# A change to a kernel

A Trainium2 kernel in raw Bass. Each change is traced through the code before it is run; then its result is given, and at the end why.

## The inputs

From the reference program:

~~~python
D_MODEL = 2048
BATCH = 1
SEQ = 1024
DEPTH = 2
CHUNK = 64
WINDOW = 128
WINDOW_CHUNKS = WINDOW // CHUNK
HEAD_DIM = 64
N_Q_HEADS = 16
N_KV_HEADS = 2
Q_PER_KV = N_Q_HEADS // N_KV_HEADS
D_ATTN = N_Q_HEADS * HEAD_DIM
D_KV = N_KV_HEADS * HEAD_DIM
D_RNN = 1024
N_RNN_BLOCKS = 16
RNN_BLOCK = D_RNN // N_RNN_BLOCKS
D_MIX = D_ATTN + D_RNN
D_IN = D_ATTN + 2 * D_KV + D_ATTN + D_RNN + D_RNN
CONV_WIDTH = 4
LRU_C = 8.0
ROPE_THETA = 10000.0
EPS = 1e-6
NEG_INF = -1e30
kernel_name = "hymba_swa_sink_rglru_hybrid"
_drawn_inputs = setup_inputs
def setup_inputs(seed: int = 0) -> dict:
    key = jax.random.key(seed)
    ks = jax.random.split(key, 16)
    f32 = jnp.float32
    x = jax.random.normal(ks[0], (BATCH, SEQ, D_MODEL), f32)
    norm_gain = 1.0 + 0.01 * jax.random.normal(ks[1], (DEPTH, D_MODEL), f32)
    w_in = jax.random.normal(ks[2], (DEPTH, D_MODEL, D_IN), f32) * D_MODEL ** -0.5
    conv_w = jax.random.normal(ks[3], (DEPTH, CONV_WIDTH, D_RNN), f32) * CONV_WIDTH ** -0.5
    conv_b = 0.01 * jax.random.normal(ks[4], (DEPTH, D_RNN), f32)
    w_rgate = jax.random.normal(ks[5], (DEPTH, N_RNN_BLOCKS, RNN_BLOCK, RNN_BLOCK), f32) * RNN_BLOCK ** -0.5
    b_rgate = 0.01 * jax.random.normal(ks[6], (DEPTH, D_RNN), f32)
    w_igate = jax.random.normal(ks[7], (DEPTH, N_RNN_BLOCKS, RNN_BLOCK, RNN_BLOCK), f32) * RNN_BLOCK ** -0.5
    b_igate = 0.01 * jax.random.normal(ks[8], (DEPTH, D_RNN), f32)
    a_c = jax.random.uniform(ks[9], (DEPTH, D_RNN), f32, minval=0.9, maxval=0.999)
    a0 = a_c ** (1.0 / LRU_C)
    lru_param = jnp.log(a0) - jnp.log1p(-a0)
    sinks = jax.random.normal(ks[10], (DEPTH, N_Q_HEADS), f32)
    w_out = jax.random.normal(ks[11], (DEPTH, D_MIX, D_MODEL), f32) * D_MIX ** -0.5
    final_gain = 1.0 + 0.01 * jax.random.normal(ks[12], (D_MODEL,), f32)
    return {"x": x, "norm_gain": norm_gain, "w_in": w_in, "conv_w": conv_w, "conv_b": conv_b,
            "w_rgate": w_rgate, "b_rgate": b_rgate, "w_igate": w_igate, "b_igate": b_igate,
            "lru_param": lru_param, "sinks": sinks, "w_out": w_out, "final_gain": final_gain}
def setup_inputs(seed=0):
    import zlib
    import numpy as np
    out = dict(_drawn_inputs(seed))
    spreads = {}
    factors = {'norm_gain': 8.0,
     'b_rgate': 8.0,
     'b_igate': 8.0,
     'sinks': 8.0,
     'final_gain': 33.621,
     'conv_b': 3.488}
    for name, (base, spread) in spreads.items():
        noise = np.random.default_rng([zlib.crc32(name.encode()), seed]).standard_normal(out[name].shape)
        drawn = base * np.exp(spread * noise) if base else spread * noise
        out[name] = __import__('jax').numpy.asarray(drawn.astype(out[name].dtype))
    for name, factor in factors.items():
        out[name] = (out[name] * factor).astype(out[name].dtype)
    return out
~~~

## The kernel

This version passes the check below. Parts that the changes do not touch are left out, as marked.

~~~python
from contextlib import ExitStack
import numpy as np
import concourse.bass as bass
from concourse import mybir
F32 = mybir.dt.float32
F32R = mybir.dt.float32r
ALU = mybir.AluOpType
ACT = mybir.ActivationFunctionType
AX_X = mybir.AxisListType.X
P = 128
DEPTH = 2
D = 2048
SEQ = 1024
TOK = 512
HALVES = SEQ // TOK
HD = 64
CH = 64
NCH = TOK // CH
KT = D // P
AT = 8
RT = 8
NKV = 2
TPK = AT // NKV
CW = 4
GW = 256
KU = 2
UPG = KT // KU
PG = 17
# ... lines 29 to 39 stand in the diff
O0 = PG * UPG
TILES = 2 * (PG + OG)
# ... lines 42 to 46 left out
X_EARLY = 8
# ... lines 48 to 51 left out
SS = (9, 2)
# ... lines 53 to 55 left out
NB = NCH * NKV
# ... lines 57 to 60 left out
XQ = 166
XS = O0 + (OG - 1) * UPG + 1
# ... lines 63 to 66 left out
C_GAIN, C_SINK, C_CW, C_CB, C_BR, C_BI, C_LAM, NPAR = 0, 16, 24, 56, 64, 72, 80, 88
def build(nc, xt, w, gates, par, fgain, cossin, ident, out):
    with ExitStack() as ctx:
        def sb(name, shape, dt=F32):
            return ctx.enter_context(nc.sbuf_tensor(name, [P, *shape], dt))
        def sem(name):
            return ctx.enter_context(nc.semaphore(name))
        operand = sb("operand", [KT, 2, TOK], F32R)
        x = sb("x", [KT, TOK])
        mixed = sb("mixed", [KT, TOK])
        q = sb("q", [AT, TOK])
        wraw = sb("wraw", [RING, KU * GW])
        wcut = sb("wcut", [RING, 2, KU * GW], F32R)
        kpad = sb("kpad", [2 * NKV, CH + TOK])
        vfeat = sb("vfeat", [CH + TOK])
        vtok = sb("vtok", [NCH, P])
        tab = sb("tab", [2, TOK])
        xcut = sb("xcut", [2, TOK], F32R)
        rstd = sb("rstd", [TOK])
# ... lines 86 to 90 left out
        xc = sb("xc", [TOK])
        sqr = sb("sqr", [2, TOK])
        mu = sb("mu", [TOK])
        acc = sb("acc", [TOK])
        gw = sb("gw", [GRING, 2, HD])
        gwcut = sb("gwcut", [2, 2, P], F32R)
# ... lines 97 to 100 left out
        pars = sb("pars", [DEPTH, NPAR])
        fg = sb("fg", [KT])
        idn = sb("idn", [P])
        ones = sb("ones", [P])
        mask = sb("mask", [CH])
        eps = sb("eps", [2])
        stat = sb("stat", [4, TPK])
# ... lines 108 to 113 stand in the diff
        ps_v = ctx.enter_context(nc.psum_tensor("ps_v", [P, TPK, CH], F32))
# ... lines 115 to 122 stand in the diff
        out_done = sem("out_done")
        out_done_p = sem("out_done_p")
        unit_done = sem("unit_done")
        ss_done = sem("ss_done")
# ... lines 127 to 131 left out
        w_hi = sem("w_hi")
# ... lines 133 to 135 left out
        sq_done = sem("sq_done")
        gained = sem("gained")
        early_sq = sem("early_sq")
        root_done = sem("root_done")
# ... lines 140 to 152 left out
        w_lo = sem("w_lo")
        op_lo = sem("op_lo")
# ... lines 155 to 158 left out
        rstd_done = sem("rstd_done")
# ... lines 160 to 168 left out
        scan_done = sem("scan_done")
        mixed_done = sem("mixed_done")
        out_ready = sem("out_ready")
# ... lines 172 to 180 stand in the diff
        def at_evac(h, l, t):
            return h * (DEPTH * TILES) + (l * TILES + t + 5)
        def at_op(h, l, mix, k):
            return h * (DEPTH * 2 * KT) + (l * 2 * KT + mix * KT + k + 1)
        def at_acc(h, n):
            return h * (3 * KT - X_EARLY - 2) + (n - X_EARLY)
        def at_sq(h, n):
            return h * (3 * KT - X_EARLY) + (n - X_EARLY)
        def bank_of(l, tile):
# ... lines 190 to 281 stand in the diff
                        for n, (a, b) in enumerate(((0, 0), (0, 1), (1, 0))):
                            if (kk, m, n) == (KU - 1, 1, 2) and s + 1 < SLOTS and STREAM[s + 1][1] == 0:
                                pe.wait_ge(evac, h * (DEPTH * TILES) + (l * TILES + 2 * STREAM[s + 1][0] + 2))
                            last = pe.matmul(bank[:, :], wcut[:, u % RING, a, c:c + P], operand[:, k, b, :],
                                             start=(k == 0 and n == 0), stop=(k == KT - 1 and n == 2))
# ... lines 287 to 292 stand in the diff
            def last_sum_of_squares(h):
                pe.wait_ge(acc_done, at_acc(h, KT * (DEPTH + 1) - 2))
                pe.wait_ge(pt_done, per_layer(h, DEPTH - 1, NB, NB))
                pe.matmul(ps_ss, ones[:, :], acc[:, :], start=True, stop=False)
                for k in (KT - 2, KT - 1):
                    pe.wait_ge(sq_done, at_sq(h, KT * DEPTH + k + 1))
                    last = pe.matmul(ps_ss, ones[:, :], sqr[:, k % 2, :], start=False, stop=k == KT - 1)
                last.then_inc(ss_done, 1)
# ... lines 301 to 332 left out
            def values(h, l, b):
                kv, c = b // NCH, b % NCH
                pe.wait_ge(pt_done, per_layer(h, l, NB, b + 1))
                if b > 0:
                    pe.wait_ge(attn_done, per_layer(h, l, NB, b))
# ... lines 338 to 341 left out
            def gate(h, l, j, which):
# ... lines 343 to 349 left out
                    pe.wait_ge(r_done, per_layer(h, l, RT, j + 1))
                for i, (a, b) in enumerate(((0, 0), (0, 1), (1, 0))):
# ... lines 352 to 361 stand in the diff
                            v_transposes(h, l, (s - VT_TR) // 2)
                        for b in range(NB):
# ... lines 364 to 367 left out
                        if s in S0:
                            scores(h, l, S0.index(s))
# ... lines 370 to 389 stand in the diff
                               scale=pars[:, gain, C_GAIN + k:C_GAIN + k + 1]).then_inc(op_hi, 1)
            def mixed_hi(h, l, k):
                n = GATES.index(("ga", k) if k < AT else ("gr", k - AT))
                act.wait_ge(mixed_done, per_layer(h, l, KT, n + 1))
                act.wait_ge(unit_done, at_unit(h, l, O0 - UPG + k // KU))
                act.activation(operand[:, k, 0, :], mixed[:, k, :], ACT.Copy).then_inc(op_hi, 1)
# ... lines 396 to 402 stand in the diff
                    act.wait_ge(acc_done, at_acc(h, i - 1))
                if k < 2 and n > 0:
# ... lines 405 to 416 stand in the diff
                to = gt[:, :] if k == 0 else gy[:, k % 2, :]
# ... lines 418 to 426 stand in the diff
                    act.wait_ge(k_done, per_layer(h, l, 5, 4))
                if n > 1:
                    act.wait_ge(q_done, per_layer(h, l, AT, n - 1) + 1)
                for quad in range(4):
                    src, dst = 32 * quad, 32 * (quad ^ 1)
                    act.activation(gy[dst:dst + 32, 1, :], bank_of(l, tile)[src:src + 32, :],
                                   ACT.Copy).then_inc(shift_done, 1)
            def key_cross(h, l):
                act.wait_ge(k_done, per_layer(h, l, 5, 4))
                for kv in range(NKV):
                    a, b = HD * kv, HD * (1 - kv)
                    act.activation(kpad[b:b + HD, NKV * kv + 1 - kv, :],
                                   kpad[a:a + HD, NKV * kv + kv, :], ACT.Copy).then_inc(cross_done, 1)
            def v_copy(h, l, i):
                act.wait_ge(vt_done, per_layer(h, l, 2, i + 1) + 1)
                act.activation(vtok[:, 4 * i:4 * i + 4, :], ps_t[:, :, :], ACT.Copy, scale=0.5).then_inc(vtok_done, 1)
# ... lines 443 to 447 left out
            def exponent(h, l, b):
# ... lines 449 to 452 left out
                for t in range(TPK):
                    act.activation(prob[:, t, :], ps_s[:, t, :], ACT.Exp, scale=HD ** -0.5,
                                   bias=stat[:, 1, t:t + 1], accum_out=stat[:, 3, t:t + 1]).then_inc(exp_done, 1)
# ... lines 456 to 472 left out
            def conv_hi(h, l, j):
                act.wait_ge(conv_done, per_layer(h, l, RT, j + 1))
                act.wait_ge(g_done, per_layer(h, l, 2 * RT, 2 * j) + 2 * GRING)
                act.activation(xcut[:, 0, :], xc[:, :], ACT.Copy).then_inc(xc_hi, 1)
            def rnn_r(h, l, j):
# ... lines 478 to 480 left out
                act.activation(r_in, ps_g[:, :], ACT.Tanh, scale=0.5,
                               bias=pars[:, l, C_BR + j:C_BR + j + 1]).then_inc(r_done, 1)
            def rnn_i(h, l, j):
                act.wait_ge(g_done, per_layer(h, l, 2 * RT, 2 * j + 2) + 2 * GRING)
                if j > 0:
                    act.wait_ge(scan_done, per_layer(h, l, RT, j))
                act.activation(i_in, ps_g[:, :], ACT.Tanh, scale=0.5,
# ... lines 488 to 493 stand in the diff
                act.activation(r_in, acc[:, :], ACT.Square).then_inc(a_done, 1)
# ... lines 495 to 522 stand in the diff
                        if l == 0 and s > 0 and s % 2 == 0 and X_EARLY + s <= KT:
                            for k in (X_EARLY + s - 2, X_EARLY + s - 1):
                                square(h, 0, k)
# ... lines 526 to 561 left out
                            if s == R0[j] + 6:
                                rnn_a(h, l, j)
# ... lines 564 to 588 stand in the diff
            dve.sem_inc(q_done, 1)
            dve.sem_inc(gw_lo, 2 * GRING)
            dve.memset(mask[:, :], NEG).then_inc(dve_set, 1)
            dve.memset(eps[:, :], EPS).then_inc(dve_set, 1)
# ... lines 593 to 608 stand in the diff
                dve.wait_ge(op_hi, at_op(h, l, 0, k))
                src, gain = (x if l == 1 else mixed), l % DEPTH
                dve.scalar_tensor_tensor(operand[:, k, 1, :], src[:, k, :], pars[:, gain, C_GAIN + k:C_GAIN + k + 1],
                                         operand[:, k, 0, :].bitcast(F32), ALU.mult, ALU.subtract).then_inc(op_lo, 1)
            def mixed_lo(h, l, k):
                dve.wait_ge(op_hi, at_op(h, l, 1, k))
                dve.tensor_tensor(operand[:, k, 1, :], mixed[:, k, :], operand[:, k, 0, :].bitcast(F32),
                                  ALU.subtract).then_inc(op_lo, 1)
            def add_square(h, n, k):
                i = n * KT + k
# ... lines 619 to 624 stand in the diff
                    ins = dve.tensor_copy(acc[:, :], sqr[:, 0, :])
                else:
                    dve.wait_ge(acc_done, at_acc(h, i))
                    ins = dve.tensor_tensor(acc[:, :], acc[:, :], sqr[:, k % 2, :], ALU.add)
                ins.then_inc(acc_done, 1)
            def add_early_square(h, k):
                dve.wait_ge(early_sq, h * X_EARLY + (X_EARLY + k + 1))
                if k > 1:
                    dve.wait_ge(early_acc, h * (X_EARLY - 1) + (X_EARLY - 1 + k - 1))
# ... lines 634 to 645 stand in the diff
                dve.tensor_tensor(gy[:, 1, :], gy[:, 1, :], tab[:, 1, :], ALU.mult).then_inc(evac, 1)
                dve.wait_ge(evac, at_evac(h, l, tile))
            def group_done(h, l, tile):
                dve.wait_ge(unit_done, at_unit(h, l, STREAM.index((tile // 2, UPG - 1))))
            def keys(h, l):
                group_done(h, l, EV_K)
                rope(h, l, 0, EV_K)
                dve.wait_ge(s_done, per_layer(h, l, NB, 1))
                for kv in range(NKV):
                    a = HD * kv
                    dve.tensor_copy(kpad[a:a + HD, NKV * kv + kv, 0:CH], khist[a:a + HD, l, :]).then_inc(k_done, 1)
                    dve.tensor_tensor(kpad[a:a + HD, NKV * kv + kv, CH:CH + TOK], gy[a:a + HD, 0, :],
                                      gy[a:a + HD, 1, :], ALU.add).then_inc(k_done, 1)
# ... lines 659 to 675 left out
            def gate_in(h, l, n):
                tile = tile_of(*GATES[n])
                group_done(h, l, tile)
                dve.tensor_tensor(gy[:, n % 2, :], bank_of(l, tile)[:, :], rstd[:, :], ALU.mult).then_inc(evac, 1)
            def silu(h, l, n):
                dve.wait_ge(gt_done, per_layer(h, l, KT, n + 1))
                dve.scalar_tensor_tensor(gy[:, n % 2, :], gt[:, :], 1.0, gy[:, n % 2, :],
                                         ALU.add, ALU.mult).then_inc(gate_done, 1)
            def gated(h, l, n):
                what, t = GATES[n]
                dve.wait_ge(gate_done, per_layer(h, l, KT, n + 1))
                if what == "ga":
                    dve.wait_ge(attn_done, per_layer(h, l, NB, NCH * (t // TPK + 1)))
                else:
                    dve.wait_ge(scan_done, per_layer(h, l, RT, t + 1))
                k = t if what == "ga" else AT + t
                dve.tensor_tensor(mixed[:, k, :], mixed[:, k, :], gy[:, n % 2, :], ALU.mult).then_inc(mixed_done, 1)
# ... lines 693 to 710 stand in the diff
            def conv(h, l, j):
                group_done(h, l, tile_of("xr", j))
                dve.tensor_copy(xr[:, 0:CW - 1], chist[:, l, j, :])
                dve.tensor_tensor(xr[:, CW - 1:], bank_of(l, tile_of("xr", j))[:, :], rstd[:, :], ALU.mult).then_inc(evac, 1)
                dve.wait_ge(evac, at_evac(h, l, tile_of("xr", j)))
                dve.tensor_copy(chist[:, l, j, :], xr[:, TOK:TOK + CW - 1])
            def taps(h, l, j, part):
                for c in (0, 1) if part == 0 else range(2, CW):
                    wc = pars[:, l, C_CW + CW * j + c:C_CW + CW * j + c + 1]
# ... lines 720 to 728 stand in the diff
                n = l * RT + j
                dve.wait_ge(gw_hi, h * (2 * DEPTH * RT) + (2 * n + 2))
                for a in (0, HD):
                    dve.tensor_tensor(gwcut[a:a + HD, 1, :, a:a + HD], gw[a:a + HD, n % GRING, :, :],
                                      gwcut[a:a + HD, 0, :, a:a + HD].bitcast(F32),
                                      ALU.subtract).then_inc(gw_lo, 1)
            def conv_lo(h, l, j):
                dve.wait_ge(xc_hi, per_layer(h, l, RT, j + 1))
                dve.tensor_tensor(xcut[:, 1, :], xc[:, :], xcut[:, 0, :].bitcast(F32),
                                  ALU.subtract).then_inc(xc_lo, 1)
            def lru_z(h, l, j):
                dve.wait_ge(r_done, per_layer(h, l, RT, j + 1))
# ... lines 741 to 753 stand in the diff
                dve.tensor_copy(hlast[:, l, j:j + 1], mixed[:, AT + j, TOK - 1:TOK])
            def residual(h, l, t):
                if l == 0 and t == 0:
                    dve.wait_ge(xres_in, h * 16 + 16)
                group_done(h, l, tile_of("o", t))
                dve.tensor_tensor(x[:, t, :], bank_of(l, tile_of("o", t))[:, :], x[:, t, :], ALU.add).then_inc(evac, 1)
            setup = [1]
            def then(ins):
# ... lines 762 to 767 stand in the diff
            then(dve.reciprocal(f, f))
            then(dve.tensor_tensor(f, f, e, ALU.mult))
            then(dve.tensor_tensor(f2, f, f, ALU.mult))
# ... lines 771 to 783 stand in the diff
            then(dve.tensor_scalar(decay4[:, :, :], pos, 4.0, None, ALU.mult))
            sinks = pars[:, :, C_SINK:C_SINK + AT]
            biases = pars[:, :, C_BR:C_BR + 2 * RT]
            dve.tensor_scalar(sinks, sinks, HD ** 0.5, None, ALU.mult).then_inc(dve_set, 1)
            dve.tensor_scalar(biases, biases, 0.5, None, ALU.mult).then_inc(dve_set, 1)
            dve.wait_ge(dve_set, 4)
# ... lines 790 to 808 stand in the diff
                            for t in (KT - 2, KT - 1):
                                add_square(h, 1, t)
                            for k in (KT - 2, KT - 1):
                                x_lo(h, 1, k)
# ... lines 813 to 852 left out
                            conv_lo(h, l, R0.index(s - 2))
# ... lines 854 to 862 stand in the diff
                                residual(h, l, 2 * g)
                                residual(h, l, 2 * g + 1)
# ... lines 865 to 881 stand in the diff
    d = np.arange(P) % HD
    cos = np.cos(ang)[:, d % 32].T
    sin = np.sin(ang)[:, d % 32].T * np.where(d < 32, -1.0, 1.0)[:, None]
    both = np.stack([cos, sin]).astype(np.float32)
    return np.ascontiguousarray(both.reshape(2, P, HALVES, TOK).transpose(0, 2, 1, 3))
def kernel(x, norm_gain, w_in, conv_w, conv_b, w_rgate, b_rgate, w_igate, b_igate,
# ... lines 888 to 890 left out
    def arr(a):
        return np.asarray(a)
    def tiles(a):
# ... lines 894 to 900 stand in the diff
    source = [first[GROUPS[g][0]] + GROUPS[g][1] for g, _ in STREAM]
    w = np.concatenate([wi, wo], axis=1)[:, source, [j for _, j in STREAM]]
    w = w.reshape(DEPTH, SLOTS, P, KU * GW)
    gates = np.stack([arr(w_rgate), arr(w_igate)], axis=3).reshape(DEPTH, RT, P, 2, HD)
    sink = np.repeat(arr(sinks).reshape(DEPTH, AT, 2), HD, axis=2).transpose(2, 0, 1)
    cw = tiles(conv_w).transpose(0, 1, 3, 2).reshape(P, DEPTH, RT * CW)
    par = np.concatenate([tiles(norm_gain), sink, cw, tiles(conv_b), tiles(b_rgate), tiles(b_igate),
                          tiles(lru_param)], axis=2)
    arrays = {"xt": xt, "w": w, "gates": gates, "par": par, "fgain": tiles(final_gain),
              "cossin": rope_tables(), "ident": np.eye(P, dtype=np.float32)}
# ... lines 911 to 919 left out
~~~

## The check

Each version is built for the chip and then run in the instruction-level simulator with its race detector on. The run must end, and the outputs must be finite and agree with the reference within bounds. A version can fail by a data race, a semaphore race, a deadlock, NaN or inf, wrong values, a read of memory that it has not written, or a refusal by the build. The simulator fills memory that was never written with NaN and refuses most reads of bytes that still belong to an earlier tile.

## Change 1, to the kernel above

~~~diff
--- before.py
+++ after.py
@@ -29,11 +29,15 @@
 OG = 8
 SLOTS = (PG + OG) * UPG
 UNITS = DEPTH * SLOTS
+TOTAL = HALVES * UNITS
 RING = 4
 AHEAD = RING - 1
 OUT_P = 5
-STORES = ((5, 6), (0, 1), (6, 8), (1, 3), (8, 11))
-STORES_P = ((3, 5), (11, 14), (14, 16))
+STORES = ((5, 7), (9, 11), (13, 15))
+STORES_S = ((7, 9), (11, 13), (15, 16))
+STORES_P = ((0, 3), (3, 5))
+STORES_W = ((0, 4), (4, 8), (8, 12), (12, 16))
+LAST = HALVES - 1
 GRING = 2
 EPS = 1e-6
 NEG = -1e30
@@ -108,6 +112,7 @@
         sp = sb("sp", [6, DEPTH, RT])
         decay4 = sb("decay4", [DEPTH, RT])
         r_in, i_in = sqr[:, 0, :], sqr[:, 1, :]
+        rout = mu
         proj = [ctx.enter_context(nc.psum_tensor(f"proj{i}", [P, TOK], F32)) for i in range(4)]
         ps_s = ctx.enter_context(nc.psum_tensor("ps_s", [P, TPK, P], F32))
         ps_t = ctx.enter_context(nc.psum_tensor("ps_t", [P, TPK, P], F32))
@@ -115,8 +120,9 @@
         ps_g = ctx.enter_context(nc.psum_tensor("ps_g", [P, TOK], F32))
         ps_ss = ps_t[:, :, :].rearrange("p a b -> p (a b)")
         w_in = [sem(f"w_in{i}") for i in range(RING)]
+        pars_in = sem("pars_in")
         par_in = sem("par_in")
-        x_in = [sem(f"x_in{i}") for i in range(KT // 2)]
+        x_in = [sem(f"x_in{i}") for i in range(KT // 2 + 1)]
         xres_in = sem("xres_in")
         tab_in = sem("tab_in")
         gw_in = [sem(f"gw_in{i}") for i in range(GRING)]
@@ -172,9 +178,9 @@
         dve_set = sem("dve_set")
         step = sem("step")
         pool_set = sem("pool_set")
-        x_free = sem("x_free")
         out_pool = sem("out_pool")
-        rstd_free = sem("rstd_free")
+        rout_done = sem("rout_done")
+        out_done_s = sem("out_done_s")
         block = ctx.enter_context(nc.Block())
         def at_unit(h, l, s):
             return h * UNITS + (l * SLOTS + s + 1)
@@ -190,92 +196,87 @@
             return proj[2 * ((l * (PG + OG) + tile // 2) % 2) + tile % 2]
         def per_layer(h, l, count, n):
             return h * (DEPTH * count) + (l * count + n)
+        def x_sem(k):
+            return x_in[KT // 2] if k == 1 else x_in[k // 2]
         @block.sync
         def _(sp_):
-            def first_load(i):
-                sp_.dma_start(mixed[:, 2 * i:2 * i + 2, :], xt[0, :, 2 * i:2 * i + 2, :]).then_inc(x_in[i], 16)
-            for dst, src in ((pars[:, :, :], par), (fg[:, :], fgain), (idn[:, :], ident)):
-                sp_.dma_start(dst, src).then_inc(par_in, 16)
-            for u in range(RING):
-                if u % 2 == 0:
-                    first_load(u // 2)
+            def x_load(h, i):
+                if i == 0:
+                    for k in range(2):
+                        sp_.dma_start(mixed[:, k, :], xt[h, :, k, :]).then_inc(x_sem(k), 16)
+                else:
+                    sp_.dma_start(mixed[:, 2 * i:2 * i + 2, :], xt[h, :, 2 * i:2 * i + 2, :]).then_inc(x_in[i], 16)
+            sp_.dma_start(mixed[:, 0, :], xt[0, :, 0, :]).then_inc(x_sem(0), 16)
+            sp_.dma_start(wraw[:, 0, :], w[0, 0]).then_inc(w_in[0], 16)
+            sp_.dma_start(mixed[:, 1, :], xt[0, :, 1, :]).then_inc(x_sem(1), 16)
+            sp_.dma_start(wraw[:, 1, :], w[0, 1]).then_inc(w_in[1], 16)
+            x_load(0, 1)
+            for u in (2, 3):
                 sp_.dma_start(wraw[:, u, :], w[0, u]).then_inc(w_in[u], 16)
-            for i in range(RING // 2, KT // 2):
-                first_load(i)
-            with sp_.Fori(0, HALVES) as h:
+            for i in range(2, KT // 2):
+                x_load(0, i)
+            for h in range(HALVES):
                 for l in range(DEPTH):
                     for s in range(SLOTS):
-                        u = l * SLOTS + s
-                        sp_.wait_ge(w_lo, h * UNITS + (u + 1))
-                        ahead = (u + RING) % UNITS
-                        sp_.dma_start(wraw[:, u % RING, :],
-                                      w[ahead // SLOTS, ahead % SLOTS]).then_inc(w_in[u % RING], 16)
+                        u = h * UNITS + l * SLOTS + s
+                        if u + RING < TOTAL:
+                            sp_.wait_ge(w_lo, u + 1)
+                            ahead = (u + RING) % UNITS
+                            sp_.dma_start(wraw[:, u % RING, :],
+                                          w[ahead // SLOTS, ahead % SLOTS]).then_inc(w_in[u % RING], 16)
                         if l == 0 and s in (4, TAB_LD):
                             sp_.wait_ge(q_done, per_layer(h, s // TAB_LD, AT, 1))
                             sp_.dma_start(tab[:, 0, :], cossin[0, h]).then_inc(tab_in, 16)
                             sp_.dma_start(tab[:, 1, :], cossin[1, h]).then_inc(tab_in, 16)
                         if l == 0 and s == 60:
-                            sp_.wait_ge(x_free, h + 1)
+                            if h > 0:
+                                sp_.wait_ge(out_done_p, 16 * len(STORES_W) * h)
                             sp_.dma_start(x[:, :, :], xt[h]).then_inc(xres_in, 16)
                         if s + 8 in R0:
                             j = R0.index(s + 8)
                             n = l * RT + j
                             sp_.wait_ge(gw_lo, h * (2 * DEPTH * RT) + (2 * n + 2))
                             sp_.dma_start(gw[:, n % GRING, :, :], gates[l, j]).then_inc(gw_in[n % GRING], 16)
-                        if l == 1 and s == O0 + 12:
+                        if l == 1 and s == O0 + 12 and h < LAST:
                             sp_.wait_ge(op_lo, at_op(h, 1, 1, KT - 1))
                             for i in range(KT // 2):
-                                sp_.dma_start(mixed[:, 2 * i:2 * i + 2, :],
-                                              xt[h + 1, :, 2 * i:2 * i + 2, :]).then_inc(x_in[i], 16)
-            for i in range(KT // 2):
-                sp_.wait_ge(x_in[i], 16 * (HALVES + 1))
-            for i in range(RING):
-                sp_.wait_ge(w_in[i], 16 * (HALVES * UNITS // RING + 1))
+                                x_load(h + 1, i)
+            for a, b in STORES_S:
+                sp_.wait_ge(out_ready, b - OUT_P)
+                sp_.dma_start(out[LAST, :, a:b, :], x[:, a:b, :]).then_inc(out_done_s, 16)
+            sp_.wait_ge(out_done_s, 16 * len(STORES_S))
         @block.gpsimd
         def _(pool):
-            pool.sem_inc(x_free, 1)
-            pool.sem_inc(rstd_free, 1)
-            pool.memset(kpad[:, :, :], 0.0).then_inc(pool_set, 1)
+            pool.memset(gwcut[:, :, :, :].bitcast(F32), 0.0).then_inc(pool_set, 1)
+            pool.memset(ones[:, :], 1.0).then_inc(pool_set, 1)
             pool.memset(khist[:, :, :], 0.0).then_inc(pool_set, 1)
             pool.memset(vhist[:, :, :], 0.0).then_inc(pool_set, 1)
-            pool.memset(gwcut[:, :, :, :].bitcast(F32), 0.0).then_inc(pool_set, 1)
-            pool.memset(ones[:, :], 1.0).then_inc(pool_set, 1)
+            pool.memset(kpad[:, :, :], 0.0).then_inc(pool_set, 1)
             pool.wait_ge(pool_set, 5)
-            with pool.Fori(0, HALVES) as h:
-                pool.wait_ge(gained, h * OUT_P + OUT_P)
-                pool.wait_ge(rstd_done, h * 3 + 3)
-                for k in range(OUT_P):
-                    pool.tensor_tensor(x[:, k, :], x[:, k, :], rstd[:, :], ALU.mult).then_inc(out_pool, 1)
-                pool.wait_ge(out_pool, h * OUT_P + OUT_P)
-                pool.sem_inc(rstd_free, 1)
-                for a, b in STORES_P:
-                    if b > OUT_P:
-                        pool.wait_ge(out_ready, h * (KT - OUT_P) + (b - OUT_P))
+            for h in range(HALVES):
+                pool.wait_ge(rout_done, h + 1)
+                pool.wait_ge(gained, h * KT + KT)
+                for k in range(OUT_P if h == LAST else KT):
+                    pool.tensor_tensor(x[:, k, :], x[:, k, :], rout[:, :], ALU.mult).then_inc(out_pool, 1)
+                for a, b in STORES_P if h == LAST else STORES_W:
+                    pool.wait_ge(out_pool, h * KT + b)
                     pool.dma_start(out[h, :, a:b, :], x[:, a:b, :]).then_inc(out_done_p, 16)
-                pool.wait_ge(out_done, (h * 16 + 16) * len(STORES))
-                pool.wait_ge(out_done_p, (h * 16 + 16) * len(STORES_P))
-                pool.sem_inc(x_free, 1)
-            pool.wait_ge(out_done, 16 * HALVES * len(STORES))
-            pool.wait_ge(out_done_p, 16 * HALVES * len(STORES_P))
+            pool.wait_ge(out_done_p, 16 * (LAST * len(STORES_W) + len(STORES_P)))
         @block.tensor
         def _(pe):
             pe.sem_inc(s_done, 1)
             pe.sem_inc(vt_done, 1)
             pe.sem_inc(g_done, 2 * GRING)
-            pe.wait_ge(par_in, 48)
-            pe.wait_ge(pool_set, 5)
             def unit(h, l, s):
                 u = l * SLOTS + s
                 g, j = STREAM[s]
                 if s == 0:
                     pe.wait_ge(evac, h * (DEPTH * TILES) + (l * TILES + 2))
                 pe.wait_ge(w_lo, h * UNITS + (u + 1))
-                if g == 0:
-                    pe.wait_ge(op_lo, at_op(h, l, 0, KU * j + KU - 1))
-                if g == PG:
-                    pe.wait_ge(op_lo, at_op(h, l, 1, KU * j + KU - 1))
                 for kk in range(KU):
                     k = KU * j + kk
+                    if g in (0, PG):
+                        pe.wait_ge(op_lo, at_op(h, l, g // PG, k))
                     for m in range(2):
                         bank = proj[2 * ((l * (PG + OG) + g) % 2) + m]
                         c = kk * GW + m * P
@@ -287,6 +288,9 @@
                 last.then_inc(unit_done, 1)
             def sum_of_squares(h, n):
                 pe.wait_ge(acc_done, at_acc(h, KT * (n + 1)))
+                if h == 0 and n == 0:
+                    pe.wait_ge(par_in, 32)
+                    pe.wait_ge(pool_set, 5)
                 if n:
                     pe.wait_ge(pt_done, per_layer(h, n - 1, NB, NB))
                 pe.matmul(ps_ss, ones[:, :], acc[:, :], start=True, stop=True).then_inc(ss_done, 1)
@@ -352,10 +356,12 @@
                     last = pe.matmul(ps_g[:, :], gwcut[:, a, which, :], xcut[:, b, :],
                                      start=i == 0, stop=i == 2)
                 last.then_inc(g_done, 1)
-            with pe.Fori(0, HALVES) as h:
+            for h in range(HALVES):
                 for l in range(DEPTH):
                     for s in range(SLOTS):
                         unit(h, l, s)
+                        if h > 0 and l == 0 and s == 1:
+                            last_sum_of_squares(h - 1)
                         if s == SS[l]:
                             sum_of_squares(h, l)
                         if s in (VT_TR, VT_TR + 2):
@@ -370,20 +376,20 @@
                         for j in range(RT):
                             if s in (R0[j] + 3, R0[j] + 4):
                                 gate(h, l, j, s - R0[j] - 3)
-                last_sum_of_squares(h)
+            last_sum_of_squares(LAST)
         @block.scalar
         def _(act):
-            def weight_hi(h, u):
-                act.wait_ge(w_in[u % RING], h * (16 * UNITS // RING) + 16 * (u // RING + 1))
+            def weight_hi(u):
+                act.wait_ge(w_in[u % RING], 16 * (u // RING + 1))
                 if u >= RING:
-                    act.wait_ge(unit_done, h * UNITS + (u - RING + 1))
+                    act.wait_ge(unit_done, u - RING + 1)
                 act.activation(wcut[:, u % RING, 0, :], wraw[:, u % RING, :], ACT.Copy).then_inc(w_hi, 1)
             def x_hi(h, l, k):
                 if l == 1:
                     act.wait_ge(evac, at_evac(h, 0, tile_of("o", k)))
                 else:
-                    act.wait_ge(x_in[k // 2], h * 16 + (16 if l == 0 else 32))
-                if l > 0 and not isinstance(h, int):
+                    act.wait_ge(x_sem(k), 16 * (h + l // DEPTH + 1))
+                if l > 0 and h >= 0:
                     act.wait_ge(unit_done, at_unit(h, l - 1, SLOTS - UPG + k // KU))
                 src, gain = (x if l == 1 else mixed), l % DEPTH
                 act.activation(operand[:, k, 0, :], src[:, k, :], ACT.Copy,
@@ -396,7 +402,9 @@
             def square(h, n, k):
                 i = n * KT + k
                 if n == 0:
-                    act.wait_ge(x_in[k // 2], h * 16 + 16)
+                    act.wait_ge(x_sem(k), 16 * (h + 1))
+                    if h > 0 and k == X_EARLY:
+                        act.wait_ge(ss_done, 3 * h)
                 else:
                     act.wait_ge(evac, at_evac(h, n - 1, tile_of("o", k)))
                 if i >= X_EARLY + 2:
@@ -405,12 +413,12 @@
                     act.wait_ge(scan_done, per_layer(h, n - 1, RT, RT))
                 src = mixed if n == 0 else x
                 act.activation(sqr[:, k % 2, :], src[:, k, :], ACT.Square).then_inc(sq_done, 1)
-                if n == DEPTH and k < OUT_P:
-                    act.wait_ge(sq_done, at_sq(h, i + 1))
-                    act.activation(x[:, k, :], x[:, k, :], ACT.Copy, scale=fg[:, k:k + 1]).then_inc(gained, 1)
+            def gain(h, k):
+                act.wait_ge(sq_done, at_sq(h, DEPTH * KT + k + 1))
+                act.activation(x[:, k, :], x[:, k, :], ACT.Copy, scale=fg[:, k:k + 1]).then_inc(gained, 1)
             def early_square(h, k):
-                act.wait_ge(x_in[k // 2], h * 16 + 32)
-                if k == 0 and not isinstance(h, int):
+                act.wait_ge(x_sem(k), 16 * (h + 2))
+                if k == 0 and h >= 0:
                     act.wait_ge(mixed_done, per_layer(h, DEPTH - 1, KT, KT))
                 if k > 2:
                     act.wait_ge(early_acc, h * (X_EARLY - 1) + (X_EARLY - 1 + k - 2))
@@ -418,9 +426,10 @@
                 act.activation(to, mixed[:, k, :], ACT.Square).then_inc(early_sq, 1)
             def root(h, n):
                 act.wait_ge(ss_done, h * 3 + n + 1)
-                if n == 0:
-                    act.wait_ge(rstd_free, h + 1)
-                act.activation(rstd[:, :], ps_ss, ACT.Sqrt, scale=1.0 / D, bias=eps[:, 0:1]).then_inc(root_done, 1)
+                if n == DEPTH:
+                    act.wait_ge(scan_done, per_layer(h, 1, RT, RT))
+                to = rout if n == DEPTH else rstd
+                act.activation(to[:, :], ps_ss, ACT.Sqrt, scale=1.0 / D, bias=eps[:, 0:1]).then_inc(root_done, 1)
             def shift(h, l, n, tile):
                 act.wait_ge(unit_done, at_unit(h, l, STREAM.index((tile // 2, UPG - 1))))
                 if n == 1:
@@ -488,6 +497,8 @@
                                bias=pars[:, l, C_BI + j:C_BI + j + 1]).then_inc(i_done, 1)
             def rnn_a(h, l, j):
                 act.wait_ge(z_done, per_layer(h, l, RT, j + 1))
+                if h > 0 and l == 0 and j == 0:
+                    act.wait_ge(out_pool, h * KT)
                 act.activation(acc[:, :], r_in, ACT.Exp, scale=-1.0).then_inc(a_done, 1)
                 act.activation(mu[:, :], r_in, ACT.Tanh).then_inc(a_done, 1)
                 act.wait_ge(a_done, per_layer(h, l, 3 * RT, 3 * j + 2))
@@ -495,28 +506,43 @@
             def rnn_mult(h, l, j):
                 act.wait_ge(m2_done, per_layer(h, l, RT, j + 1))
                 act.activation(mu[:, :], mu[:, :], ACT.Sqrt, scale=0.0625).then_inc(mult_done, 1)
-            act.wait_ge(par_in, 48)
+            act.dma_start(pars[:, :, :], par).then_inc(pars_in, 16)
+            act.dma_start(idn[:, :], ident).then_inc(par_in, 16)
+            act.dma_start(fg[:, :], fgain).then_inc(par_in, 16)
+            act.wait_ge(pars_in, 16)
+            for k in (0, 1):
+                x_hi(-1, DEPTH, k)
+                weight_hi(k)
+            for k in (2, 3):
+                x_hi(-1, DEPTH, k)
+            for u in (2, 3):
+                weight_hi(u)
             lam = pars[:, :, C_LAM:C_LAM + RT]
             act.activation(sp[:, 0, :, :], lam, ACT.Abs).then_inc(act_set, 1)
             act.wait_ge(act_set, 1)
             act.activation(sp[:, 1, :, :], sp[:, 0, :, :], ACT.Exp, scale=-1.0).then_inc(abs_done, 1)
-            for u in range(RING):
-                if u % 2 == 0:
-                    for k in (u, u + 1):
-                        x_hi(-1, DEPTH, k)
-                weight_hi(0, u)
             for k in range(RING, X_EARLY):
                 x_hi(-1, DEPTH, k)
             for k in range(X_EARLY):
                 early_square(-1, k)
-            act.wait_ge(dve_set, 4)
-            with act.Fori(0, HALVES) as h:
+            act.wait_ge(pool_set, 5)
+            act.wait_ge(par_in, 32)
+            for h in range(HALVES):
                 for l in range(DEPTH):
                     for s in range(SLOTS):
-                        u = l * SLOTS + s
-                        if u > 0:
-                            weight_hi(h, u + AHEAD)
-                        act.wait_ge(w_hi, h * UNITS + (u + AHEAD + 1))
+                        u = h * UNITS + l * SLOTS + s
+                        if u > 0 and u + AHEAD < TOTAL:
+                            weight_hi(u + AHEAD)
+                            act.wait_ge(w_hi, u + AHEAD + 1)
+                        if h == 0 and l == 0 and s == SS[0]:
+                            act.wait_ge(dve_set, 4)
+                        if h > 0 and l == 0 and s == 0:
+                            for k in (KT - 2, KT - 1):
+                                square(h - 1, DEPTH, k)
+                            for k in (KT - 2, KT - 1):
+                                gain(h - 1, k)
+                        if h > 0 and l == 0 and s == 2:
+                            root(h - 1, DEPTH)
                         if l == 0 and s % 2 and X_EARLY + s < KT:
                             for k in (X_EARLY + s - 1, X_EARLY + s):
                                 x_hi(h, 0, k)
@@ -564,25 +590,27 @@
                         for k in range(KT):
                             if s == (MS + k // 2 if k < KT - 2 else MS + 10 + 2 * (k % 2)):
                                 mixed_hi(h, l, k)
-                            if s == XS + k // 2 and k < (KT - 2, X_EARLY)[l]:
+                            if s == XS + k // 2 and k < (KT - 2, X_EARLY)[l] and (l == 0 or h < LAST):
                                 x_hi(h, l + 1, k)
-                            if l == 1 and k < X_EARLY and s == XQ + 2 * k:
+                            if l == 1 and h < LAST and k < X_EARLY and s == XQ + 2 * k:
                                 early_square(h, k)
                         for g in range(OG - 1):
                             if s == O0 + UPG * (g + 1):
-                                square(h, l + 1, 2 * g)
-                                square(h, l + 1, 2 * g + 1)
-                for k in (KT - 2, KT - 1):
-                    square(h, 2, k)
-                weight_hi(h, UNITS + AHEAD)
-                root(h, 2)
-                act.activation(eps[:, 1:2], eps[:, 0:1], ACT.Copy)
-                for a, b in STORES:
-                    if b <= OUT_P:
-                        act.wait_ge(out_pool, h * OUT_P + b)
-                    else:
-                        act.wait_ge(out_ready, h * (KT - OUT_P) + (b - OUT_P))
-                    act.dma_start(out[h, :, a:b, :], x[:, a:b, :]).then_inc(out_done, 16)
+                                for k in (2 * g, 2 * g + 1):
+                                    square(h, l + 1, k)
+                                for k in (2 * g, 2 * g + 1):
+                                    if l == 1:
+                                        gain(h, k)
+            for k in (KT - 2, KT - 1):
+                square(LAST, DEPTH, k)
+            act.activation(eps[:, 1:2], eps[:, 0:1], ACT.Sqrt)
+            root(LAST, DEPTH)
+            for k in (KT - 2, KT - 1):
+                gain(LAST, k)
+            for a, b in STORES:
+                act.wait_ge(out_ready, b - OUT_P)
+                act.dma_start(out[LAST, :, a:b, :], x[:, a:b, :]).then_inc(out_done, 16)
+            act.wait_ge(out_done, 16 * len(STORES))
         @block.vector
         def _(dve):
             dve.sem_inc(evac, 4)
@@ -593,16 +621,15 @@
             dve.memset(chist[:, :, :, :], 0.0)
             dve.memset(hlast[:, :, :], 0.0).then_inc(step, 1)
             first = SETUP
-            dve.wait_ge(par_in, 48)
-            dve.wait_ge(pool_set, 5)
+            dve.wait_ge(pars_in, 16)
             dve.wait_ge(step, 1)
             count = [0]
-            def mark(ins, h):
+            def mark(ins):
                 ins.then_inc(step, 1)
                 count[0] += 1
-                dve.wait_ge(step, h * STEPS + (first + count[0]))
-            def weight_lo(h, u):
-                dve.wait_ge(w_hi, h * UNITS + (u + 1))
+                dve.wait_ge(step, first + count[0])
+            def weight_lo(u):
+                dve.wait_ge(w_hi, u + 1)
                 dve.tensor_tensor(wcut[:, u % RING, 1, :], wraw[:, u % RING, :],
                                   wcut[:, u % RING, 0, :].bitcast(F32), ALU.subtract).then_inc(w_lo, 1)
             def x_lo(h, l, k):
@@ -619,6 +646,8 @@
                 dve.wait_ge(sq_done, at_sq(h, i + 1))
                 if n == 0 and k == X_EARLY:
                     dve.wait_ge(early_acc, h * (X_EARLY - 1) + (X_EARLY - 1))
+                    if h > 0:
+                        dve.wait_ge(ss_done, 3 * h)
                     ins = dve.tensor_tensor(acc[:, :], gt[:, :], sqr[:, k % 2, :], ALU.add)
                 elif k == 0:
                     dve.wait_ge(ss_done, h * 3 + n)
@@ -634,12 +663,15 @@
                 dve.tensor_tensor(gt[:, :], gt[:, :], gy[:, k % 2, :], ALU.add).then_inc(early_acc, 1)
             def reciprocal_root(h, n):
                 dve.wait_ge(root_done, h * 3 + n + 1)
-                dve.reciprocal(rstd[:, :], rstd[:, :]).then_inc(rstd_done, 1)
-                dve.wait_ge(rstd_done, h * 3 + n + 1)
+                if n == DEPTH:
+                    dve.reciprocal(rout[:, :], rout[:, :]).then_inc(rout_done, 1)
+                else:
+                    dve.reciprocal(rstd[:, :], rstd[:, :]).then_inc(rstd_done, 1)
+                    dve.wait_ge(rstd_done, h * DEPTH + n + 1)
             def tables(h, l):
                 dve.wait_ge(tab_in, per_layer(h, l, 32, 32))
                 dve.tensor_tensor(tab[:, 0, :], tab[:, 0, :], rstd[:, :], ALU.mult)
-                mark(dve.tensor_tensor(tab[:, 1, :], tab[:, 1, :], rstd[:, :], ALU.mult), h)
+                mark(dve.tensor_tensor(tab[:, 1, :], tab[:, 1, :], rstd[:, :], ALU.mult))
             def rope(h, l, n, tile):
                 dve.tensor_tensor(gy[:, 0, :], bank_of(l, tile)[:, :], tab[:, 0, :], ALU.mult)
                 dve.wait_ge(shift_done, per_layer(h, l, 4 * (AT + 1), 4 * n + 4))
@@ -693,18 +725,18 @@
             def softmax_max(h, l, b):
                 kv, c = b // NCH, b % NCH
                 dve.wait_ge(s_done, per_layer(h, l, NB, b + 1) + 1)
-                if c == 0:
+                if c == 0 and h == 0:
                     mark(dve.tensor_tensor(ps_s[:, :, 0:CH], ps_s[:, :, 0:CH],
-                                           mask[:, :].unsqueeze(1).to_broadcast([P, TPK, CH]), ALU.add), h)
-                mark(dve.tensor_reduce(stat[:, 0, :], ps_s[:, :, :], AX_X, ALU.max), h)
+                                           mask[:, :].unsqueeze(1).to_broadcast([P, TPK, CH]), ALU.add))
+                mark(dve.tensor_reduce(stat[:, 0, :], ps_s[:, :, :], AX_X, ALU.max))
                 sink = pars[:, l, C_SINK + TPK * kv:C_SINK + TPK * kv + TPK]
-                mark(dve.tensor_tensor(stat[:, 0, :], stat[:, 0, :], sink, ALU.max), h)
-                mark(dve.tensor_tensor(stat[:, 2, :], sink, stat[:, 0, :], ALU.subtract), h)
+                mark(dve.tensor_tensor(stat[:, 0, :], stat[:, 0, :], sink, ALU.max))
+                mark(dve.tensor_tensor(stat[:, 2, :], sink, stat[:, 0, :], ALU.subtract))
                 dve.tensor_scalar(stat[:, 1, :], stat[:, 0, :], -HD ** -0.5, None, ALU.mult).then_inc(max_done, 1)
             def softmax_norm(h, l, b):
                 dve.wait_ge(exp_done, per_layer(h, l, (TPK + 1) * NB, (TPK + 1) * (b + 1)))
-                mark(dve.tensor_tensor(stat[:, 3, :], stat[:, 3, :], stat[:, 2, :], ALU.add), h)
-                mark(dve.reciprocal(stat[:, 3, :], stat[:, 3, :]), h)
+                mark(dve.tensor_tensor(stat[:, 3, :], stat[:, 3, :], stat[:, 2, :], ALU.add))
+                mark(dve.reciprocal(stat[:, 3, :], stat[:, 3, :]))
                 dve.tensor_tensor(prob[:, :, :], prob[:, :, :],
                                   stat[:, 3, :].unsqueeze(2).to_broadcast([P, TPK, P]),
                                   ALU.mult).then_inc(p_done, 1)
@@ -720,9 +752,9 @@
                     src = xr[:, c:c + TOK]
                     if c == 0:
                         mark(dve.tensor_scalar(xc[:, :], src, wc, pars[:, l, C_CB + j:C_CB + j + 1],
-                                               ALU.mult, ALU.add), h)
+                                               ALU.mult, ALU.add))
                     elif c < CW - 1:
-                        mark(dve.scalar_tensor_tensor(xc[:, :], src, wc, xc[:, :], ALU.mult, ALU.add), h)
+                        mark(dve.scalar_tensor_tensor(xc[:, :], src, wc, xc[:, :], ALU.mult, ALU.add))
                     else:
                         dve.scalar_tensor_tensor(xc[:, :], src, wc, xc[:, :], ALU.mult, ALU.add).then_inc(conv_done, 1)
             def gate_weights_lo(h, l, j):
@@ -741,13 +773,13 @@
                 dve.tensor_scalar(r_in, r_in, 1.0, decay4[:, l, j:j + 1], ALU.add, ALU.mult).then_inc(z_done, 1)
             def lru_input(h, l, j):
                 dve.wait_ge(i_done, per_layer(h, l, RT, j + 1))
-                mark(dve.scalar_tensor_tensor(i_in, i_in, 1.0, xc[:, :], ALU.add, ALU.mult), h)
+                mark(dve.scalar_tensor_tensor(i_in, i_in, 1.0, xc[:, :], ALU.add, ALU.mult))
             def lru_m2(h, l, j):
                 dve.wait_ge(a_done, per_layer(h, l, 3 * RT, 3 * j + 3))
                 dve.scalar_tensor_tensor(mu[:, :], r_in, 1.0, mu[:, :], ALU.add, ALU.mult).then_inc(m2_done, 1)
             def lru_scan(h, l, j):
                 dve.wait_ge(mult_done, per_layer(h, l, RT, j + 1))
-                mark(dve.tensor_tensor(i_in, i_in, mu[:, :], ALU.mult), h)
+                mark(dve.tensor_tensor(i_in, i_in, mu[:, :], ALU.mult))
                 dve.tensor_tensor_scan(mixed[:, AT + j, :], acc[:, :], i_in, hlast[:, l, j:j + 1],
                                        ALU.mult, ALU.add).then_inc(scan_done, 1)
                 dve.wait_ge(scan_done, per_layer(h, l, RT, j + 1))
@@ -762,6 +794,15 @@
                 ins.then_inc(step, 1)
                 setup[0] += 1
                 dve.wait_ge(step, setup[0])
+            for k in (0, 1):
+                x_lo(-1, DEPTH, k)
+                weight_lo(k)
+            for k in (2, 3):
+                x_lo(-1, DEPTH, k)
+            for u in (2, 3):
+                weight_lo(u)
+            for k in range(RING, X_EARLY):
+                x_lo(-1, DEPTH, k)
             dve.wait_ge(abs_done, 1)
             e, f, f2, poly, pos = (sp[:, n, :, :] for n in (1, 2, 3, 4, 5))
             then(dve.tensor_scalar(f, e, 2.0, None, ALU.add))
@@ -771,13 +812,6 @@
             then(dve.tensor_scalar(poly, f2, 1.0 / 17, None, ALU.mult))
             for n in (15, 13, 11, 9, 7, 5, 3):
                 then(dve.scalar_tensor_tensor(poly, poly, 1.0 / n, f2, ALU.add, ALU.mult))
-            for u in range(RING):
-                if u % 2 == 0:
-                    for k in (u, u + 1):
-                        x_lo(-1, DEPTH, k)
-                weight_lo(0, u)
-            for k in range(RING, X_EARLY):
-                x_lo(-1, DEPTH, k)
             then(dve.scalar_tensor_tensor(poly, poly, 1.0, f, ALU.add, ALU.mult))
             then(dve.tensor_scalar(pos, pars[:, :, C_LAM:C_LAM + RT], -1.0, 0.0, ALU.mult, ALU.max))
             then(dve.scalar_tensor_tensor(pos, poly, 2.0, pos, ALU.mult, ALU.add))
@@ -790,19 +824,25 @@
             assert setup[0] == SETUP
             for k in range(1, X_EARLY):
                 add_early_square(-1, k)
-            with dve.Fori(0, HALVES) as h:
+            dve.wait_ge(pool_set, 5)
+            for h in range(HALVES):
                 for l in range(DEPTH):
                     for s in range(SLOTS):
-                        u = l * SLOTS + s
-                        if u > 0:
-                            weight_lo(h, u + AHEAD)
-                        dve.wait_ge(w_lo, h * UNITS + (u + AHEAD + 1))
+                        u = h * UNITS + l * SLOTS + s
+                        if u > 0 and u + AHEAD < TOTAL:
+                            weight_lo(u + AHEAD)
+                            dve.wait_ge(w_lo, u + AHEAD + 1)
+                        if h > 0 and l == 0 and s == 0:
+                            for t in (KT - 2, KT - 1):
+                                residual(h - 1, 1, t)
                         if l == 0 and s % 2 and X_EARLY + s < KT:
                             for k in (X_EARLY + s - 1, X_EARLY + s):
                                 x_lo(h, 0, k)
                         if l == 0 and s > 0 and s % 2 == 0 and X_EARLY + s <= KT:
                             for k in (X_EARLY + s - 2, X_EARLY + s - 1):
                                 add_square(h, 0, k)
+                        if h > 0 and l == 0 and s == 3:
+                            reciprocal_root(h - 1, DEPTH)
                         if l == 1 and s == 0:
                             for t in (KT - 2, KT - 1):
                                 residual(h, 0, t)
@@ -854,9 +894,9 @@
                         for k in range(KT):
                             if s == (MS + k // 2 if k < KT - 2 else MS + 10 + 2 * (k % 2)):
                                 mixed_lo(h, l, k)
-                            if s == XS + k // 2 and k < (KT - 2, X_EARLY)[l]:
+                            if s == XS + k // 2 and k < (KT - 2, X_EARLY)[l] and (l == 0 or h < LAST):
                                 x_lo(h, l + 1, k)
-                            if l == 1 and 0 < k < X_EARLY and s == XQ + 2 * k:
+                            if l == 1 and h < LAST and 0 < k < X_EARLY and s == XQ + 2 * k:
                                 add_early_square(h, k)
                         for g in range(OG - 1):
                             if s == O0 + UPG * (g + 1):
@@ -865,17 +905,14 @@
                             if s == O0 + UPG * (g + 1) + 1:
                                 add_square(h, l + 1, 2 * g)
                                 add_square(h, l + 1, 2 * g + 1)
-                for t in (KT - 2, KT - 1):
-                    residual(h, 1, t)
-                weight_lo(h, UNITS + AHEAD)
-                reciprocal_root(h, 2)
-                for k in range(OUT_P, KT):
-                    dve.scalar_tensor_tensor(x[:, k, :], x[:, k, :], fg[:, k:k + 1], rstd[:, :],
-                                             ALU.mult, ALU.mult).then_inc(out_ready, 1)
-                mark(dve.memset(mask[:, :], 0.0), h)
-            assert count[0] == STEPS, count[0]
+            for t in (KT - 2, KT - 1):
+                residual(LAST, 1, t)
+            reciprocal_root(LAST, DEPTH)
+            dve.wait_ge(rout_done, HALVES)
+            for k in range(OUT_P, KT):
+                dve.wait_ge(gained, LAST * KT + k + 1)
+                dve.tensor_tensor(x[:, k, :], x[:, k, :], rout[:, :], ALU.mult).then_inc(out_ready, 1)
 SETUP = 17
-STEPS = DEPTH * (1 + NKV + 5 * NB + (3 + 1 + 1) * RT) + 1
 def rope_tables():
     inv = 10000.0 ** (-np.arange(0, HD, 2, dtype=np.float32) / np.float32(HD))
     ang = np.arange(SEQ, dtype=np.float32)[:, None] * inv.astype(np.float32)[None, :]
@@ -894,7 +931,6 @@
         a = arr(a)
         return np.moveaxis(a.reshape(*a.shape[:-1], -1, P), -1, 0)
     xt = arr(x)[0].T.reshape(KT, P, HALVES, TOK).transpose(2, 1, 0, 3)
-    xt = np.concatenate([xt, xt[:1]])
     wi = arr(w_in).reshape(DEPTH, UPG, KU, P, PG, GW).transpose(0, 4, 1, 3, 2, 5)
     wo = arr(w_out).reshape(DEPTH, UPG, KU, P, OG, GW).transpose(0, 4, 1, 3, 2, 5)
     first = {"q": 0, "kv": 4, "ga": 5, "xr": 9, "gr": 13, "o": PG}
~~~

### Trace

1. The diff in order.
   - Constants: `TOTAL` = 800, new store lists, `LAST` = 1.
   - `rout = mu` is an alias, so no new space.
   - Semaphores: `pars_in`, a ninth `x_in`, `rout_done` and `out_done_s` arrive; `x_free` and `rstd_free` go.
   - SP: x tiles 0 and 1 load separately, the loop is unrolled, the wrap-around loads go, and SP stores x at the end.
   - Pool: memsets reordered, and the output scaling uses `rout`.
   - PE: start-up waits move into `sum_of_squares`, `op_lo` is waited on per k, and `last_sum_of_squares(h-1)` moves to s = 1 of the next half.
   - ACT: parameter loads, global `weight_hi(u)`, a separate `gain`, and root/square tails moved into the next half.
   - DVE: the matching moves, a mask only at h = 0, `STEPS` removed, new final scaling.
   - Host: `xt` loses its third half.

2. x loads. Is every wait matched? `x_sem(0)` is `x_in[0]`, `x_sem(1)` is `x_in[8]`, the others `x_in[k // 2]`. `x_hi(-1, 2, k)` waits for 16*(-1+1+1) = 16; `x_hi(0, 2, k)` waits for 32; `square(1, 0, k)` waits for 32. Each semaphore has one DMA in flight. The reload waits for `at_op(0, 1, 1, 15)` = 64, which follows the last reads of `mixed`. `x_load(h + 1, i)` runs only for h < LAST, so the two-half `xt` is not overrun.

3. Weights. u = 0 to 3 are prepared before the loop. At u = 1 `weight_hi(4)` waits for `unit_done` 1. At u = 400 `weight_hi(403)` waits for 400 and `w_in[3]` >= 16*101; SP issued that load at u = 399. At u = 796 the last is 799, and SP's last load is issued at u = 795. Loads and waits agree.
   The self-waits on `w_hi`/`w_lo` vanish at u = 0 and u = 797 to 799. Does other work lean on them? The last g work is at s = 192 and 193, and the tail operations have their own `evac`, `sq_done`, `root_done` and `gained` waits. At u = 0 the setup chain ends in `step`, `dve_set` and `early_acc` waits. Nothing printed is left bare.

4. Start-up. PE no longer waits for parameters first. Unit 0 reads only `wcut` and `operand`, guarded by `w_lo` and by `op_lo` 1 and 2. `ones` is first read at s = 9, behind `par_in` 32 and `pool_set` 5; the two DMAs on `par_in` sum to 32. ACT's gain read of `pars` follows `pars_in` 16, and DVE waits for it as well. ACT waits for `pool_set` 5 and `par_in` 32 before its loop; DVE waits for `pool_set` before the loop that touches `khist` and `kpad`. `eps` and the halved biases are covered by `dve_set` 4 at s = 9, and PE issues no sum for `root` to read before s = 9.
   Does the start deadlock? ACT issues x0, w0, x1, w1, x2, x3, w2, w3, then `abs_done`, then x4 to x7. DVE follows the same order and waits for `abs_done` after x7, with nothing on ACT waiting for DVE in between except early squares. Their `early_acc` waits start at k = 3, whose adds DVE reaches after setup, which needs only `abs_done`. No cycle.

5. The half boundary, h = 1, l = 0.
   - PE unit 0 waits for `evac` 102 = 4 + 98, so every tile except residuals 14 and 15. The last group sits in proj banks 2 and 3 ((25+24) % 2 = 1); group 0 of h = 1 uses banks 0 and 1 ((0+0) % 2). Entry to the next group waits for 104, which includes both residuals.
   - DVE s = 0: `weight_lo(403)`, then `residual(0, 1, 14)` and 15.
   - ACT s = 0: `weight_hi(403)`, squares 14 and 15 after `evac`, then gains.
   - PE after unit 1: `last_sum_of_squares(0)` needs `at_acc(0, 46)` = 38, which DVE completed at s = 193, and `at_sq(0, 47)` and 48 from ACT s = 0.
   - ACT s = 2: `weight_hi(405)` needs `unit_done` 402, which unit 1 gives before the sum; then `root(0, 2)` waits for `ss_done` 3.
   - DVE s = 2: `add_square(1, 0, 8)` needs ACT's square after root; s = 3: the reciprocal. No circular wait.

6. `acc` and `sqr` are reused there. Could the squares of half 1 overwrite them under the PE? `square` at k = 8 has `act.wait_ge(ss_done, 3 * h)`, and `add_square` has the same wait before writing `acc`. Counts: `sq_done` is 8+16+16 = 40 per half, `acc_done` 8+16+14 = 38, which match `at_sq` and `at_acc`. The moved squares keep their place in the sequence.

7. `ps_ss` aliases `ps_t`. Can `sum_of_squares(1, 0)` at s = 9 collide with ACT's root read, which the Trainium skill's PSUM page makes a hardware error? It waits for `at_acc(1, 16)`; the last of those adds is a DVE operation at s = 8, after `reciprocal_root(0, 2)` at s = 3, which waited for `root_done` 3. So the read is complete. The preceding transposes are closed by `pt_done`.

8. `rout` = `mu`. ACT's root waits for `scan_done` 16 of the half, after DVE's last `mu` read in `lru_scan`. DVE reciprocates after `root_done`, Pool reads after `rout_done`. The next writer is `rnn_a(1, 0, 0)`, which has `act.wait_ge(out_pool, h * KT)` = 16; Pool makes 16 products in half 0. DVE's `lru_m2` follows ACT through `a_done`. At LAST, DVE itself waits for `rout_done` 2 before reading, which meets the VectorE page's warning on same-engine read-after-write.

9. `rstd` loses its `rstd_free` guard. Pool no longer reads it. `root(1, 0)` waits for `ss_done` 4, which follows DVE's s = 8 adds, later in DVE order than all half 0 reads of `rstd`. Its count is now 2 per half and the wait reads `h * DEPTH + n + 1`: 3 for h = 1, n = 0. Agrees.

10. x and the stores. `gain` waits for its own square, so the in-place scaling follows the read; 16 per half: 14 inside, 2 at the boundary or tail. Pool waits for `gained` 16, then 32. Half 0 stores wait for `out_pool` 4, 8, 12, 16. SP overwrites x at s = 60 of h = 1 after `out_done_p` 64; half 1's Pool stores depend on that reload, so they cannot fill the count early. At LAST, Pool covers 0–5; ACT 5–7, 9–11, 13–15; SP 7–9, 11–13, 15–16: all sixteen once. `out_ready` b - 5 reaches 11, equal to DVE's eleven products. All stores have final waits.

11. Arithmetic. Squares precede gain, and the result is x * fg * rout as before. The mask formerly became 0 after half 0; omitting the add at h = 1 is equal. `mark` numbers run on globally; the removed `STEPS` formula (1 + 2 + 5*NB + 5*RT per layer) is covered by printed `mark` calls, so no left-out caller with the old signature is indicated. `gain` as a local variable in `x_hi` does not clash with the function. Setup count: 1 + 16 = 17.

12. The early squares and `x_hi` for half 2 are dropped under `h < LAST`; nothing at LAST waits for them. Operands on Pool are all SBUF, so its lack of PSUM access is respected.

13. Weighing: no fault was found. The riskiest new access is `rout` in `mu`, read by Pool while half 1 begins; `act.wait_ge(out_pool, h * KT)` closes it. Left-out lines that use `mu` or `rstd_done` remain a small doubt. The forecast is a pass.

Verdict before the run: it passes the check (chance of passing: 90 in 100).

### Result

The version passed the check. It also gave the right result on a Trainium2 chip.

## Why change 1 passed

A near version failed with a semaphore race:

~~~text
SemaphoreRace: Activation (I-14045) waits for semaphore $106 x_in0 >= 16, which can be met by SP (I-52) (incremented it to 16) and also by SP (I-54) (incremented it to 32): on hardware the wait may pass after either.
~~~

From that version to this one:

~~~diff
--- before.py
+++ after.py
@@ -123,5 +123,5 @@
         pars_in = sem("pars_in")
         par_in = sem("par_in")
-        x_in = [sem(f"x_in{i}") for i in range(KT // 2)]
+        x_in = [sem(f"x_in{i}") for i in range(KT // 2 + 1)]
         xres_in = sem("xres_in")
         tab_in = sem("tab_in")
@@ -197,6 +197,6 @@
         def per_layer(h, l, count, n):
             return h * (DEPTH * count) + (l * count + n)
-        def x_landed(h, k):
-            return 32 * h + 16 * (k + 1) if k < 2 else 16 * (h + 1)
+        def x_sem(k):
+            return x_in[KT // 2] if k == 1 else x_in[k // 2]
         @block.sync
         def _(sp_):
@@ -204,10 +204,10 @@
                 if i == 0:
                     for k in range(2):
-                        sp_.dma_start(mixed[:, k, :], xt[h, :, k, :]).then_inc(x_in[0], 16)
+                        sp_.dma_start(mixed[:, k, :], xt[h, :, k, :]).then_inc(x_sem(k), 16)
                 else:
                     sp_.dma_start(mixed[:, 2 * i:2 * i + 2, :], xt[h, :, 2 * i:2 * i + 2, :]).then_inc(x_in[i], 16)
-            sp_.dma_start(mixed[:, 0, :], xt[0, :, 0, :]).then_inc(x_in[0], 16)
+            sp_.dma_start(mixed[:, 0, :], xt[0, :, 0, :]).then_inc(x_sem(0), 16)
             sp_.dma_start(wraw[:, 0, :], w[0, 0]).then_inc(w_in[0], 16)
-            sp_.dma_start(mixed[:, 1, :], xt[0, :, 1, :]).then_inc(x_in[0], 16)
+            sp_.dma_start(mixed[:, 1, :], xt[0, :, 1, :]).then_inc(x_sem(1), 16)
             sp_.dma_start(wraw[:, 1, :], w[0, 1]).then_inc(w_in[1], 16)
             x_load(0, 1)
@@ -389,5 +389,5 @@
                     act.wait_ge(evac, at_evac(h, 0, tile_of("o", k)))
                 else:
-                    act.wait_ge(x_in[k // 2], x_landed(h + l // DEPTH, k))
+                    act.wait_ge(x_sem(k), 16 * (h + l // DEPTH + 1))
                 if l > 0 and h >= 0:
                     act.wait_ge(unit_done, at_unit(h, l - 1, SLOTS - UPG + k // KU))
@@ -403,5 +403,5 @@
                 i = n * KT + k
                 if n == 0:
-                    act.wait_ge(x_in[k // 2], x_landed(h, k))
+                    act.wait_ge(x_sem(k), 16 * (h + 1))
                     if h > 0 and k == X_EARLY:
                         act.wait_ge(ss_done, 3 * h)
@@ -418,5 +418,5 @@
                 act.activation(x[:, k, :], x[:, k, :], ACT.Copy, scale=fg[:, k:k + 1]).then_inc(gained, 1)
             def early_square(h, k):
-                act.wait_ge(x_in[k // 2], x_landed(h + 1, k))
+                act.wait_ge(x_sem(k), 16 * (h + 2))
                 if k == 0 and h >= 0:
                     act.wait_ge(mixed_done, per_layer(h, DEPTH - 1, KT, KT))
~~~

The riskiest spot is the split first load: x tiles 0 and 1 now arrive by separate DMAs, back to back from SP with nothing between them but a weight load. What holds it is `return x_in[KT // 2] if k == 1 else x_in[k // 2]`, with the list enlarged to `KT // 2 + 1`: tile 0 counts on `x_in[0]`, tile 1 on `x_in[8]`, so `act.wait_ge(x_sem(k), 16 * (h + l // DEPTH + 1))` at 16 can be met only by its own tile's load.

In the near version both loads incremented `x_in[0]`, and `x_landed` gave 16 for tile 0 and 32 for tile 1. The message names SP I-52 (to 16) and I-54 (to 32) as either able to meet the wait for 16. I-14045 is likely `x_hi(-1, DEPTH, 0)`; `early_square(-1, 0)` waits for the same value, and no line is named.

The rule is in the message and in the Trainium skill's DMA page: up to 16 engines finish independently, and two DMAs in flight on one semaphore can fill each other's count. The page records stale reads on trn2; no chip run of the near version is shown.

The reload is safe too: SP waits for `at_op(0, 1, 1, KT - 1)` = 64 before it, after the first half's reads of `mixed`.

The trace in hindsight. The forecast was right. Step 2 decided it: tile 0 on `x_in[0]`, tile 1 on `x_in[8]`, waits at 16 then 32, the reload behind `op_lo` 64. It states "Each semaphore has one DMA in flight", which is the property the near version lacked, though it does not spell out that a shared count could be met by the wrong load.



The counts recompute: 38 `acc_done` and 40 `sq_done` per half, `rstd_done` 3 at h = 1, `out_done_p` 64, eleven `out_ready`, 17 setup steps.

Step 13's doubt about unseen uses of `mu` and `rstd_done`, and step 11's inference about left-out `mark` callers, rested on left-out lines; the passing run settles them for the simulator, and the chip run gave right values.

To carry over. When a change splits one load into several DMAs that can be in flight together, check that a wait for an early piece counts on a semaphore no other piece in flight increments. A threshold of 16 on a semaphore shared by DMAs in flight together does not identify which DMA landed.
